# A change to a kernel

A Trainium2 kernel in raw Bass. Each change is traced through the code before it is run; then its result is given, and at the end why.

## The inputs

From the reference program:

~~~python
D_MODEL = 1024
BATCH = 1
SEQ = 256
DEPTH = 2
DEC_BATCH = 8
DEC_SEQ = 1
PAST_LEN = 2048
PAGE_SIZE = 128
S5_WIDTH = D_MODEL // 2
S5_GROUP = 16
S5_GROUPS = S5_WIDTH // S5_GROUP
S5_STATE = 64
GDN_HEAD_DIM = 128
GDN_WIDTH = D_MODEL // 2
GDN_HEADS = GDN_WIDTH // GDN_HEAD_DIM
GDN_CONV = 4
GDN_CHUNK = 64
QKV_WIDTH = 3 * GDN_WIDTH
D_FF = (7 * D_MODEL) // 2
N_EXPERTS = 8
TOP_K = 2
N_DENSE = (DEPTH + 1) // 2
N_MOE = DEPTH // 2
N_MOD = 6
NORM_EPS = 1e-6
L2_EPS = 1e-6
IN_SIZES = (S5_WIDTH, QKV_WIDTH, GDN_WIDTH, GDN_HEADS, GDN_HEADS, D_MODEL, D_MODEL)
IN_COLS = S5_WIDTH + QKV_WIDTH + GDN_WIDTH + 2 * GDN_HEADS + 2 * D_MODEL
kernel_name = 'hybrid_s5_gdn_adaln_moe_step'
~~~

The reference program's inputs, by name, type and shape:

~~~text
x_prompt: float32 [1, 256, 1024]
x_sample: float32 [8, 1, 1024]
c_prompt: float32 [1, 1024]
c_sample: float32 [8, 1024]
state_s5_re: float32 [2, 8, 32, 64]
state_s5_im: float32 [2, 8, 32, 64]
state_gdn: float32 [2, 8, 4, 128, 128]
state_conv: float32 [2, 8, 3, 1536]
g_mix: float32 [2, 1024]
g_ffn: float32 [2, 1024]
g_final: float32 [1024]
w_ada: float32 [2, 1024, 6144]
b_ada: float32 [2, 6144]
w_in: float32 [2, 1024, 4616]
s5_lambda_re: float32 [2, 32, 64]
s5_lambda_im: float32 [2, 32, 64]
s5_log_dt: float32 [2, 32]
s5_b_re: float32 [2, 32, 64, 16]
s5_b_im: float32 [2, 32, 64, 16]
s5_c_re: float32 [2, 32, 16, 64]
s5_c_im: float32 [2, 32, 16, 64]
s5_d: float32 [2, 512]
w_s5_glu: float32 [2, 512, 2048]
gdn_conv_w: float32 [2, 4, 1536]
gdn_a_log: float32 [2, 4]
gdn_dt_bias: float32 [2, 4]
gdn_norm_w: float32 [2, 128]
w_gdn_out: float32 [2, 512, 1024]
w_out: float32 [2, 1024, 1024]
w_ffn_gate_up: float32 [1, 1024, 7168]
w_ffn_down: float32 [1, 3584, 1024]
w_router: float32 [1, 1024, 8]
b_router: float32 [1, 8]
w_exp_gate_up: float32 [1, 8, 1024, 7168]
w_exp_down: float32 [1, 8, 3584, 1024]
~~~

## The kernel

This version passes the check below. Parts that the changes do not touch are left out, as marked.

~~~python
import math
from contextlib import ExitStack
import numpy as np
import concourse.bass as bass
from concourse import mybir
ALU = mybir.AluOpType
ACT = mybir.ActivationFunctionType
AX = mybir.AxisListType
F32 = mybir.dt.float32
F32R = mybir.dt.float32r
I32 = mybir.dt.int32
P = 128
D = 1024
SEQ = 256
NB = 8
N = SEQ + NB
KD = D // P
DEPTH = 2
S5W = D // 2
# ... lines 20 to 24 left out
QT = 3 * NH
TAPS = 4
HALF = SEQ // 2
NC = SEQ // HALF
FF = 7 * D // 2
FT = FF // P
NE = 8
CAP = 128
PASSES = -(-N // CAP)
# ... lines 34 to 37 left out
ADA_T = 6 * D // P
# ... lines 39 to 54 left out
CH = 512
# ... lines 56 to 58 left out
for _n, _w in (("g_mix", KD), ("g_ffn", KD), ("b_ada", ADA_T), ("s5_d", UT), ("conv_w", TAPS * QT), ("gdn_w", 1),
               ("lam_re", JT), ("lam_im", JT), ("log_dt", JT), ("a_log", NH), ("dt_bias", NH), ("g_final", KD),
               ("b_router", NE), ("quad", 4)):
# ... lines 62 to 66 left out
def trunk_program(nc, x_in, c_in, cols_in, masks_in, iota_in, sel_in, bpk_in, cpk_in, bt_in, s5s_in, gdn_in, conv_in,
                  wab_in, wr_in, w_in, y_out, s5_out, gdnp_out, gdns_out, conv_out):
    with ExitStack() as ctx:
        def sb(name, shape, dt=F32):
            return ctx.enter_context(nc.sbuf_tensor(name, shape, dt))
        sems = {}
        def sem(name):
            if name not in sems:
                sems[name] = ctx.enter_context(nc.semaphore(name))
            return sems[name]
        xT = sb("xT", [P, KD, N])
# ... lines 78 to 89 left out
        selw = sb("selw", [P, NE, NE])
        ones = sb("ones", [P, P])
        cT = sb("cT", [P, KD, 32])
        mods = sb("mods", [P, DEPTH, ADA_T, 1 + NB])
# ... lines 94 to 98 left out
        wr = sb("wr", [P, KD, NE])
# ... lines 100 to 102 left out
        tmp = sb("tmp", [P, 2, N])
        ssb = tmp[:, 1, :]
# ... lines 105 to 115 left out
        ini = sb("ini", [P, 4])
        rt = sb("rt", [P, 3, NE])
        rtx = sb("rtx", [P, 12, NE])
        pick = sb("pick", [P, 2, 3, NE + 2])
        cnt = sb("cnt", [1, 1], I32)
        ywt = sb("ywt", [P, 1])
        bank = [ctx.enter_context(nc.psum_tensor(f"bank{b}", [P, 512], F32)) for b in range(8)]
# ... lines 123 to 151 left out
        xsq = cv[:, 0:KD, :]
        mats = {}
        for i, names in enumerate(("decT vn", "dec y", "ln vb", "lnT", "att", "e", "eT", "p", "pT", "kbg nwT", "kg", "qg")):
# ... lines 155 to 163 left out
        sg = tmp
# ... lines 165 to 169 left out
        gsplit = [(over(f"ghi{i}", [P, SLOT * P], a, b), over(f"glo{i}", [P, SLOT * P], c, e))
                  for i, (a, b, c, e) in enumerate(pairs)]
        hth, htl = over("hth", [P, 3, D], slab_at, 0), over("htl", [P, 3, D], where(bpk), 0)
        acc = cv[:, 0:KD, :]
# ... lines 174 to 179 left out
        yh = over("yh", [P, D], arena_at, at_e + 4 * CH)
        yl = over("yl", [P, D], slab_at, QT * (3 + N) + KD * N + 4)
        dcT = over("dcT", [P, N], arena_at, at_e + 4 * CH + D)
        dsel = over("dsel", [P, 3, PAIR], arena_at, at_e + 4 * CH + D + N)
        dw = ar(at_e + 4 * CH + D + N + 3 * PAIR, 3, CAP)
        iota = ar(at_e + 4 * CH + D + N + 3 * PAIR + 3 * CAP, PASSES * CAP)
        def col(l, name, i=0, w=None):
            at, width = COLS[name]
            return cols[:, l, at + i:at + i + (width - i if w is None else w)]
# ... lines 189 to 192 left out
        def open_bank(pe, name, readers=1):
# ... lines 194 to 199 left out
            return bank[b]
        def filled(eng, name):
            b, n, _ = group[name]
            eng.wait_ge(full[b], n)
            return bank[b]
# ... lines 205 to 235 left out
        count = {}
        def then(eng, ins, name):
            count[name] = count.get(name, 0) + 1
            ins.then_inc(sem(name), 1)
            eng.wait_ge(sem(name), count[name])
        def takes(eng, ins, name):
            gives(ins, name)
            b, _, n = group[name]
            eng.wait_ge(free[b], n)
        LOADS = ("x", "c", "cols", "masks", "iota", "sel", "s5s", "conv0", "wab", "wr")
        for b in range(8):
            sem(f"full{b}")
        ld = {n: sem(f"in_{n}") for n in LOADS}
        block = ctx.enter_context(nc.Block())
        WARM = {("ffn", 0): 11, ("mix", 1): 7, ("ffn", 1): 12}
        TURN = 6
        LAG = SPL - 1
# ... lines 253 to 258 stand in the diff
            return b[:, :].rearrange("p (a b) -> p a b", b=PAIR)
        def rounds_of(eng, body):
# ... lines 261 to 267 stand in the diff
                with eng.Fori(1, PASSES) as a:
                    body.begin(a * (NE + 1), a * (NP + 1), a)
# ... lines 270 to 276 stand in the diff
        def turned_after(m):
            return [c for c in range(NCH) if m == KD * (c + 1) + TURN + SPL]
        Y_AFTER = [7, 11, 15]
        def out_at(l, i):
            return (MIX1_END if l else MIX0_END) - OUT_S + i
        def units(step):
            steps = list(UNITS)
            at = sum(UNITS[s] for s in steps[:steps.index(step)])
            return range(at, at + UNITS[step])
        def ada_ends(l):
            n = len(ADA_IN[l])
            return [2 * -(-ADA_S * (i + 1) // (2 * n)) - 1 for i in range(n)]
        def count_rms(tag):
            return {("mix", 0): 1, ("ffn", 0): 2, ("mix", 1): 3, ("ffn", 1): 4, ("end", 0): 5}[tag]
        @block.tensor
        def _(pe):
            def rms(tag):
                if tag == ("mix", 0):
                    pe.wait_ge(sem("ones_done"), 1)
                ps = open_bank(pe, ("rms",) + tag)
                for k in range(KD):
                    pe.wait_ge(sem("sq_done"), KD * (count_rms(tag) - 1) + k + 1)
                    ins = pe.matmul(ps[:, 0:N], ones[:, :], xsq[:, k, :], start=k == 0, stop=k == KD - 1)
# ... lines 300 to 302 left out
                if tag in WARM:
                    name = ("warm",) + tag
                    ps = open_bank(pe, name, 0)
                    for i in range(WARM[tag]):
                        ins = pe.matmul(ps[:, 0:N], ones[:, :], xT[:, i % KD, :], start=True, stop=True)
# ... lines 308 to 323 left out
            def bu(l, i):
                ps = [open_bank(pe, ("bu", l, 2 * i + h)) for h in range(2)]
                for slot in range(2):
                    if slot:
                        pe.wait_ge(sem("bu_half"), 2 * (UT * l + i + 1))
                    for c in range(2):
                        for odd, w in ((0, abk), (1, bpk)):
                            for h in range(2):
                                a = 32 * (2 * slot + h)
                                o = (2 * slot + c) * HALF
                                ins = pe.matmul(ps[h][:, o:o + HALF], w[a:a + 32, i, c, :],
                                                uT[a:a + 32, i, odd:SEQ:2], start=odd == 0, stop=odd == 1)
# ... lines 336 to 366 left out
            def ada_slots(n):
                for _ in range(n):
# ... lines 369 to 372 left out
                    for jj in range(2):
# ... lines 374 to 376 left out
                        ins = pe.matmul(bank[7][32 * j:32 * j + 32, :], cT[:, at // 2, :],
# ... lines 378 to 393 left out
            def mixer(l):
# ... lines 395 to 426 left out
                for j in range(1, S5_STEPS, 2):
# ... lines 428 to 434 left out
                    if j - 2 in ends:
                        ada_turn(*ADA_IN[l][ends.index(j - 2)])
                    if j in Y_AFTER:
                        s5_y(l, Y_AFTER.index(j))
# ... lines 439 to 462 left out
            def out_product(ps, i, b, xh, xl, first, last, begins, frees):
                hi, lo = gsplit[i % len(gsplit)]
                for n, (w, x) in enumerate(((hi, xh), (lo, xh), (hi, xl))):
# ... lines 466 to 508 left out
            def s5_y(l, i):
# ... lines 510 to 514 left out
                pe.matmul(ps[:, 0:SEQ:2], kbd[:, i, :], uT[:, i, 0:SEQ:2], start=True, stop=False)
                for c in range(2):
                    for jj in range(4):
                        j = 4 * i + jj
                        pe.matmul(ps[32 * jj:32 * jj + 32, 0:SEQ:2], cka[:, j, c, :], st[:, j % 8, c, 0:HALF],
                                  start=False, stop=c == 1)
                for c in range(2):
                    for jj in range(4):
                        j = 4 * i + jj
                        pe.matmul(ps[32 * jj:32 * jj + 32, 1:SEQ:2], ckk[:, j, c, :], st[:, j % 8, c, 1:1 + HALF],
                                  start=c == 0, stop=c == 1)
                for c in range(2):
                    for jj in range(4):
                        j = 4 * i + jj
                        ins = pe.matmul(ps[32 * jj:32 * jj + 32, SEQ:N], cpk[:, j, c, :], s5s[:, l, j, c, :],
# ... lines 530 to 540 left out
            def token_sums(name, squares, n):
                ps = open_bank(pe, name)
                for g in range(3):
                    m = P if g < 2 else NB
                    for i in range(n):
                        ins = pe.matmul(ps[0:m, n * g + i:n * g + i + 1], squares[:, i, P * g:P * g + m], ones[:, 0:1],
                                        start=True, stop=True)
                close(ins, name)
            def gdn(l, fill):
# ... lines 550 to 606 left out
                for s in range(3):
                    for c in range(NC):
                        taken(pe, ("p", l, c) if s == 0 else ("xT", l, s - 1, c))
                        pe.wait_ge(sem("lev_done"), NC * (3 * l + s) + c + 1)
                        batch4(("yl", l, s, c), one(at("eT", c), at("p", c)))
                    fill(f"yl{s}")
                    for c in range(NC):
                        taken(pe, ("yl", l, s, c))
                        if s < 2:
                            batch4(("x", l, s, c), one(at("pT", c), at("y", c)))
                        batch4(("xT", l, s, c), one(at("y", c), at("pT", c)))
                    fill(f"x{s}")
                for c in range(NC):
                    taken(pe, ("xT", l, 2, c))
# ... lines 621 to 649 left out
            def gdn_samples(l, fill):
# ... lines 651 to 658 left out
                close(pe.matmul(ps[:, 0:2 * hb], ones[0:NB, :], dg[:, :, :, :].rearrange("p a h b -> p (a h b)"),
                                start=True, stop=True), name)
                for h in range(NH):
# ... lines 662 to 666 left out
                    for b in range(NB):
                        i = h % 2 * NB + b
                        ins = pe.matmul(ps[:, 2 * i:2 * i + 2], s0[:, h * NB + b, :], cv[:, h:h + NH + 1:NH, SEQ + b],
# ... lines 670 to 674 left out
                close(pe.matmul(ps[:, 0:hb], ones[:, :], sx[:, 0, 0:hb], start=True, stop=True), name)
# ... lines 676 to 702 left out
            def split_product(o, part, xh, xl, first, last, begins):
                wh, wl = part(whi), part(wlo)
                for n, (w, x) in enumerate(((wh, xh), (wl, xh), (wh, xl))):
# ... lines 706 to 709 left out
            def dense():
                drained()
                BODY = 4 * RING
                with pe.Fori(0, UP_S // BODY) as it:
                    for s in range(BODY):
# ... lines 715 to 718 left out
                        for k in range(KD):
                            if s == 0:
                                pe.wait_ge(sem("hl_done"), k + 2)
                            ins = split_product(bank[2 * (f % 2) + half][:, 0:N],
# ... lines 723 to 726 left out
                for m in range(KD):
                    if m >= 2:
                        pe.wait_ge(sem("down_taken"), m - 1)
                    for k in range(FT):
# ... lines 731 to 736 left out
                        ins = split_product(bank[4 + m % 2][:, 0:N], lambda t: t[:, s % SPL, i * P:(i + 1) * P],
                                            ahi[:, k, :], alo[:, k, :], k == 0, k == FT - 1, i == 0)
                    ins.then_inc(sem("down_full"), 1)
                pe.wait_ge(sem("down_taken"), KD)
                stream.pos += FFN_S
            def experts_setup():
# ... lines 743 to 745 left out
                for k in range(KD):
                    pe.wait_ge(sem("h_act"), 2 * KD + k + 1)
                    for g in range(3):
                        m = P if g < 2 else NB
                        ins = pe.matmul(ps[g][0:m, 0:NE], hT[:, k, P * g:P * g + m], wr[:, k, :],
# ... lines 751 to 763 left out
                for g in range(4):
                    m = P if g != 2 else NB
                    o = ps[0:m, 8 * g:8 * g + 8]
                    for a in range(min(g, 3)):
                        ka = P if a < 2 else NB
                        ins = pe.matmul(o, ones[0:ka, 0:m], rt[0:ka, a, :], start=a == 0, stop=g == 3 and a == 2)
# ... lines 770 to 773 left out
            class Experts:
                def gather(self, i, pg, sets=2):
                    if i == 0:
                        pe.wait_ge(sem("dsel_done"), pg * 1 + 1)
                    if i >= sets:
                        pe.wait_ge(sem("gh_done"), pg * 4 + (i - sets + 1))
                        pe.wait_ge(sem("gl_done"), pg * 4 + (i - sets + 1))
                    for m in (2 * i, 2 * i + 1):
                        for part, src in enumerate((hth, htl)):
                            for t in range(3):
                                ins = pe.matmul(bank[2 * (i % sets) + part][:, PAIR * (m % 2):PAIR * (m % 2) + PAIR],
                                                src[:, t, m * P:(m + 1) * P], dsel[:, t, :], start=t == 0, stop=t == 2)
                    ins.then_inc(sem("gather_full"), 1)
                def combine(self, m, g):
                    if m == 0:
                        pe.wait_ge(sem("ye_done"), g * 2 + 2)
                    pe.wait_ge(sem("down_taken"), g * KD + (KD + m - 1))
                    pe.matmul(bank[4 + m % 2][:, 0:N], yh[:, m * P:(m + 1) * P], dcT[:, :], start=True, stop=False)
                    pe.matmul(bank[4 + m % 2][:, 0:N], yl[:, m * P:(m + 1) * P], dcT[:, :],
                              start=False, stop=True).then_inc(sem("down_full"), 1)
# ... lines 794 to 802 stand in the diff
                base = FFN_S
                if sub == 0:
                    pe.wait_ge(sem("gh_done"), pg * 4 + 4)
                    pe.wait_ge(sem("gl_done"), pg * 4 + 4)
                mine = slice(CAP * sub, CAP * sub + CAP)
                def turn(c):
                    pe.wait_ge(sem("act_done"), q * NCH + (FT + 1 + c + 1))
                    if c == 0:
                        pe.wait_ge(sem("dcT_done"), q * 1 + 1)
                    if c >= 2:
                        pe.wait_ge(sem("turned_done"), q * NCH + (c - 1))
                    for t in range(CH // P):
                        ins = pe.transpose(bank[4 + c % 2][:, CAP * t:CAP * t + CAP], erow[0:CAP, c % 2, t * P:(t + 1) * P],
                                           ident[0:CAP, 0:CAP])
                    ins.then_inc(sem("turned_full"), 1)
                for s in range(UP_S):
                    c, k = s // KD, s % KD
                    pe.wait_ge(sem("lo_done"), q * FFN_S + (base + s + 1))
# ... lines 821 to 823 left out
                    o = [bank[2 * (c % 2) + half][0:CAP, :] for half in range(2)]
                    for n, (x, part) in enumerate(((gh, 0), (gh, 1), (gl, 0))):
                        for half in range(2):
                            ins = pe.matmul(o[half], x[:, k, mine], w[part][:, CH * half:CH * half + CH],
# ... lines 828 to 836 left out
                    if s == DCT:
                        pe.wait_ge(sem("dw_done"), g * 3 + 3)
                        pe.wait_ge(sem("down_taken"), g * KD + 2 * KD - 1)
                        for t in range(3):
                            m = P if t < 2 else NB
                            ins = pe.transpose(bank[4][0:CAP, P * t:P * t + m], dw[0:m, t, :], ident[0:m, 0:m])
                        ins.then_inc(sem("dcT_full"), 1)
                for s in range(DOWN_S):
# ... lines 845 to 849 left out
                    for n, (x, part) in enumerate(((eh, 0), (eh, 1), (el, 0))):
                        for half in range(2):
                            ins = pe.matmul(bank[6 + half][0:CAP, :], x[:, s, :], w[part][:, CH * half:CH * half + CH],
                                            start=s == 0 and n == 0, stop=s == FT - 1 and n == 2)
                            if n == 0 and half == 0:
                                ins.then_inc(sem("spl_used"), 1)
                            if s == FT - 1 and n == 2:
                                ins.then_inc(sem("ye_full"), 1)
                    if s == TURN:
                        turn(NCH - 1)
                    if sub and UP_S + s in GATHER:
                        self.gather(GATHER.index(UP_S + s), pg + 1)
            mixer(0)
            rms(("ffn", 0))
            dense()
            mixer(1)
            rms(("ffn", 1))
            experts_setup()
            rounds_of(pe, Experts())
            for k in range(KD):
                pe.wait_ge(sem("sq_done"), KD * (count_rms(("end", 0)) - 1) + k + 1)
                ins = pe.matmul(bank[0][:, 0:N], ones[:, :], xsq[:, k, :], start=k == 0, stop=k == KD - 1)
            ins.then_inc(sem("end_full"), 1)
        @block.sync
        def _(sp):
            def segment(n0, n1, before, gone, each):
                def load(n, at=None):
                    sp.dma_start(ring[:, n % RING, :], w_in[n if at is None else at]).then_inc(landed[n % RING], 16)
                for n in range(n0, n0 + RING):
                    before(n - RING)
                    load(n)
                whole = (n1 - n0 - RING) // RING
                with sp.Fori(0, whole) as i:
                    for r in range(RING):
                        sp.wait_ge(sem(gone), i * RING + (each + r + 1))
                        load(n0 + RING + r, i * RING + (n0 + RING + r))
                for n in range(n0 + RING * (whole + 1), n1):
                    sp.wait_ge(sem(gone), each + n - n0 - RING + 1)
                    load(n)
            def mixer_slot(l, n0, n1):
                def wait(n):
                    if n == n1 - 1:
                        filled(sp, ("wo", l, KD - 1))
                    else:
                        sp.wait_ge(used, (MIX0_END - 1) * l + n - n0 + 1)
# ... lines 895 to 921 left out
            for e in range(1, NE):
# ... lines 923 to 925 left out
            with sp.If(most > CAP):
                with sp.Fori(1, PASSES) as a:
                    with sp.Fori(0, NE) as e:
                        expert_weights(a * NE + e, e, 0, FFN_S)
# ... lines 930 to 934 left out
        def _(act):
            act.dma_start(cT[:, :, :], c_in).then_inc(ld["c"], 16)
            act.dma_start(cols[:, :, :], cols_in).then_inc(ld["cols"], 16)
            act.dma_start(xT[:, :, :], x_in).then_inc(ld["x"], 16)
            act.dma_start(masks[:, :, :], masks_in).then_inc(ld["masks"], 16)
            act.wait_ge(sem("ones_done"), 1)
            act.activation(rstd[:, 0:1], ones[:, 0:1], ACT.Silu)
# ... lines 942 to 944 left out
            def squares(done=None, n=0):
                for k in range(KD):
                    if done:
                        act.wait_ge(sem(done), n + k + 1)
                    act.activation(xsq[:, k, :], xT[:, k, :], ACT.Square).then_inc(sem("sq_done"), 1)
            def root_next():
                act.activation(ini[:, 0:1], ones[:, 0:1], ACT.Sqrt)
# ... lines 952 to 954 left out
            def shift(l, at, n):
                for k in range(KD):
                    act.wait_ge(sem("h_scaled"), KD * ((0, 2, 3)[n]) + k + 1)
                    act.activation(hT[:, k, 0:SEQ], hT[:, k, 0:SEQ], ACT.Identity,
                                   bias=mods[:, l, at + k, 0:1]).then_inc(sem("h_act"), 1)
            def ada_copy(n):
# ... lines 961 to 963 left out
                act.activation(adas[:, :], bank[7][:, :], ACT.Copy).then_inc(sem("ada_copied"), 1)
            def unit(l, u):
# ... lines 966 to 968 left out
                else:
# ... lines 970 to 974 left out
                    gives(act.activation(tmp[:, m % 2, :], ps[:, 0:N], ACT.Sigmoid), name)
            def mixer(l):
# ... lines 977 to 980 left out
                squares("x_ffn" if l else None)
# ... lines 982 to 986 left out
                for m in range(UT + S5_STEPS):
# ... lines 988 to 998 left out
                    if UT <= m < UT + QT:
                        taken(act, name)
                        act.activation(cv[:, m - UT, 0:SEQ], raw[:, m - UT, 0:SEQ], ACT.Copy,
# ... lines 1002 to 1018 left out
                    if m >= UT and m - UT in ada_ends(l):
                        ada_copy(ADAS.index(ADA_IN[l][ada_ends(l).index(m - UT)]) + 1)
# ... lines 1021 to 1057 left out
                for s in range(3):
                    if s:
                        fill(f"x{s - 1}")
                    for c in range(NC):
                        name = ("yl", l, s, c)
                        ps = filled(act, name)
                        gives(act.activation(mats["y"][c], ps[:, :].rearrange("p (h t) -> p h t", h=NH), ACT.Copy), name)
                    fill(f"yl{s}")
# ... lines 1066 to 1084 left out
                ada_copy(ADAS.index(ADA_LATE[l]) + 1)
# ... lines 1086 to 1108 left out
            def outward(l):
# ... lines 1110 to 1113 left out
                for i, (k0, k1) in enumerate(((0, 1), (1, 3), (3, 5))):
# ... lines 1115 to 1133 left out
            act.activation(hh[:, :, SEQ:N], hT[:, :, SEQ:N], ACT.Copy).then_inc(sem("hh_done"), 1)
            for k in range(KD):
                act.wait_ge(sem("h_scaled"), KD + k + 1)
                act.activation(hh[:, k, 0:SEQ], hT[:, k, 0:SEQ], ACT.Identity,
                               bias=mods[:, 0, 24 + k, 0:1]).then_inc(sem("hh_done"), 1)
# ... lines 1139 to 1143 left out
            def dense_tile(it, f):
                act.wait_ge(sem("up_full"), it * (BODY // 2) + (f + 1))
                act.wait_ge(sem("act_done"), it * (BODY // 2) + (f + 1))
                act.activation(sg[:, f % 2, :], bank[2 * (f % 2)][:, 0:N], ACT.Silu).then_inc(sem("silu_done"), 1)
# ... lines 1148 to 1163 left out
            for k in range(KD):
                act.wait_ge(sem("x_mix"), KD + k + 1)
                act.activation(xsq[:, k, :], xT[:, k, :], ACT.Square).then_inc(sem("sq_done"), 1)
# ... lines 1167 to 1173 left out
            act.activation(ini[:, 1:2], ones[:, 0:1], ACT.Exp)
# ... lines 1175 to 1178 left out
                for half in range(2):
                    name = ("ht", g, half)
                    ps = filled(act, name)
                    gives(act.activation(hth[0:m, g, 512 * half:512 * half + 512], ps[0:m, :], ACT.Copy), name)
            act.wait_ge(sem("sel_done"), 1)
            act.activation(rtx[:, 6:9, :], rtx[:, 6:9, :], ACT.Exp).then_inc(sem("rexp_done"), 1)
            class Experts:
                def gathered(self, i, pg, sets=2):
                    act.wait_ge(sem("gather_full"), pg * 4 + (i + 1))
                    act.activation(gh[:, 2 * i:2 * i + 2, :], both(bank[2 * (i % sets)]),
                                   ACT.Copy).then_inc(sem("gh_done"), 1)
                def rows(self, g):
                    act.wait_ge(sem("ywt_done"), g + 1)
                    for half in range(2):
                        act.wait_ge(sem("ye_full"), g * 2 + (half + 1))
                        act.activation(yh[:, 512 * half:512 * half + 512], bank[6 + half][:, :], ACT.Copy,
                                       scale=ywt[:, 0:1]).then_inc(sem("yh_done"), 1)
# ... lines 1196 to 1203 stand in the diff
                for m in range(FFN_S):
                    n = MIX1_END + m
                    if not (a is None and e == 0 and m < LAG):
                        high(n % RING, q * (16 * FFN_S // RING) + 16 * (n // RING + 1), m, q * FFN_S + (FFN_S + m + 1))
                    for c in silu_after(m):
                        act.wait_ge(sem("up_full"), q * NCH + (FT + c + 1))
                        act.wait_ge(sem("act_done"), q * NCH + (FT + 1 + c - 1))
                        act.activation(srow[0:CAP, c % 2, :], bank[2 * (c % 2)][0:CAP, :],
                                       ACT.Silu).then_inc(sem("silu_done"), 1)
                    for c in turned_after(m):
                        act.wait_ge(sem("turned_full"), q * NCH + (c + 1))
                        act.activation(eh[:, 4 * c:4 * c + 4, :],
                                       bank[4 + c % 2][:, 0:4 * CAP].rearrange("p (a b) -> p a b", b=CAP),
                                       ACT.Copy).then_inc(sem("eh_done"), 1)
                    if m == ROWS:
                        self.rows(g)
                    if sub and m - LAG in GATHER:
                        self.gathered(GATHER.index(m - LAG), pg + 1)
            rounds_of(act, Experts())
            root_next()
            squares("x_ffn", KD)
            root(5)
        @block.vector
        def _(v):
            def d(ins):
                then(v, ins, "v")
            def bc(ap, shape):
                return ap.broadcast_to(shape)
            def mean_root(ps, n, width):
                return v.tensor_scalar(ssb[:, :], ps[:, 0:N], 1.0 / width, EPS, ALU.mult, ALU.add)
            state = {"norms": 0}
            def inverse_root(l, which):
# ... lines 1236 to 1239 left out
                takes(v, mean_root(ps, n, D), name)
                v.tensor_copy(ini[:, 3:4], ssb[:, 0:1]).then_inc(sem("ss_done"), 1)
                v.wait_ge(sem("root_done"), n + 1)
                d(v.reciprocal(rstd[:, :], rstd[:, :]))
            def norm(l, which, g, at, after=None):
                mod = mods[:, l]
# ... lines 1246 to 1249 left out
                hs = hT[:, :, SEQ:N]
                d(v.tensor_tensor(hs, xT[:, :, SEQ:N], bc(rstd[:, None, SEQ:N], [P, KD, NB]), ALU.mult))
                d(v.tensor_tensor(hs, hs, mod[:, at + 8:at + 16, 1:1 + NB], ALU.mult))
                v.tensor_tensor(hs, hs, mod[:, at:at + 8, 1:1 + NB], ALU.add).then_inc(sem("h_smp"), 1)
                for k in range(KD):
                    v.scalar_tensor_tensor(hT[:, k, 0:SEQ], xT[:, k, 0:SEQ], mod[:, at + 8 + k, 0:1], rstd[:, 0:SEQ],
# ... lines 1256 to 1262 left out
            def ts(o, a, s1, s2, op0, op1=ALU.bypass):
                if s2 is None:
# ... lines 1265 to 1283 left out
            def ada_mod(l, rd):
                name = ("adt", l, rd)
                ps = filled(v, name)[:, :].rearrange("p (t j x) -> p j t x", t=4, j=4)[:, :, :, 0:1 + NB]
                o = mods[:, l, 16 * rd:16 * rd + 16, :].rearrange("p (j t) b -> p j t b", t=4)
# ... lines 1288 to 1391 left out
            def s5_direct(l):
# ... lines 1393 to 1397 left out
                v.tensor_copy(ini[:, 3:4], kbd[:, 0, 0:1]).then_inc(sem("kbd_done"), 1)
            def s5_masked(l):
                for m in range(UT):
                    taken(v, ("in", l, m))
                v.tensor_tensor(mu.rearrange("p (u a b) -> p u a b", a=4, b=NB),
                                bc(uT[:, :, None, SEQ:N], [P, UT, 4, NB]),
# ... lines 1404 to 1461 left out
            def conv_tile(l, i):
                taken(v, ("in", l, UT + i))
                w = lambda t: col(l, "conv_w", QT * t + i, 1)
                o = cv[:, i, 0:SEQ]
                v.wait_ge(sem("tap_done"), QT * l + i + 1)
                for t in range(1, TAPS):
                    d(v.scalar_tensor_tensor(o, raw[:, i, t:t + SEQ], w(t), o, ALU.mult, ALU.add))
            def conv_samples(l):
                W = [P, QT, NB]
                wv = lambda t: bc(col(l, "conv_w", QT * t, QT)[:, :, None], W)
                o = cv[:, :, SEQ:N]
# ... lines 1473 to 1476 left out
                for t in range(1, TAPS):
                    src = conv0[:, l, :, :, t] if t < 3 else raw[:, :, 3 + SEQ:3 + N]
                    tt(e, src, wv(t), ALU.mult)
# ... lines 1480 to 1483 left out
                d(v.tensor_copy(cvo[:, :, 0, :], raw[:, :, SEQ:SEQ + 3]))
                d(v.tensor_copy(cvo[:, :, 1:1 + NB, 0:2], conv0[:, l, :, :, 1:3]))
                v.tensor_copy(cvo[:, :, 1:1 + NB, 2], raw[:, :, 3 + SEQ:3 + N]).then_inc(sem("cvo_done"), 1)
# ... lines 1487 to 1509 left out
            def qk_sums(l):
# ... lines 1511 to 1519 left out
                v.tensor_copy(ini[:, 3:4], qn[:, 0:1]).then_inc(sem("nrm_ss"), 1)
# ... lines 1521 to 1531 left out
            def samples_in(l):
                name = ("rs", l)
                ps = filled(v, name)[:, 0:2 * NH * NB].rearrange("p (h b) -> p h b", b=NB)
                x = cv[:, 0:2 * NH, SEQ:N]
# ... lines 1536 to 1540 left out
                q, k = (cv[:, NH * i:NH * i + NH, SEQ:N] for i in range(2))
# ... lines 1542 to 1545 left out
            def gdn(l, fill):
# ... lines 1547 to 1558 left out
                v.tensor_copy(ini[:, 3:4], gd[:, 8, 0:1]).then_inc(sem("gdx_done"), 1)
# ... lines 1560 to 1571 left out
                for c in range(NC):
# ... lines 1573 to 1579 left out
                    v.tensor_copy(ini[:, 3:4], mats["ln"][c][:, 0, 0:1]).then_inc(sem("ln_done"), 1)
# ... lines 1581 to 1615 left out
                for s in range(3):
# ... lines 1617 to 1619 left out
                    for c in range(NC):
                        filled(v, ("xT", l, s, c))
                        for n, m in (("p", "x"), ("pT", "xT"))[s == 2:]:
# ... lines 1623 to 1635 left out
            def gdn_samples(l, fill):
                hb = NH * NB
                vv = cv[:, 2 * NH:3 * NH, SEQ:N]
# ... lines 1639 to 1658 left out
                v.tensor_tensor(oT[:, :, SEQ:N], r(o), r(t), ALU.add).then_inc(sem("os_done"), 1)
# ... lines 1660 to 1665 left out
                v.tensor_copy(ini[:, 3:4], eg[:, 0:1]).then_inc(sem("vm_done"), 1)
# ... lines 1667 to 1681 left out
            def output_sums(l):
# ... lines 1683 to 1686 left out
                v.tensor_copy(ini[:, 3:4], qn[:, 0:1]).then_inc(sem("on_ss"), 1)
# ... lines 1688 to 1690 left out
            def gdn_output(l):
# ... lines 1692 to 1698 left out
                o = oT[:, :, SEQ:N]
                takes(v, v.tensor_tensor(o, o, ps, ALU.mult), name)
                v.tensor_copy(ini[:, 3:4], oT[:, 0, 0:1]).then_inc(sem("o_done"), 1)
            def unit(l, u):
# ... lines 1703 to 1709 left out
                v.tensor_tensor(ga, ga, tmp[:, m % 2, :], ALU.mult).then_inc(sem("glu_done"), 1)
            def mixer(l):
# ... lines 1712 to 1744 left out
                for j in range(S5_STEPS):
# ... lines 1746 to 1756 left out
                    if j % 2 and j - 2 in ends:
                        ada_mod(*ADA_IN[l][ends.index(j - 2)])
                    if j in Y_AFTER:
                        s5_output(l, Y_AFTER.index(j))
# ... lines 1761 to 1764 left out
                v.tensor_copy(ini[:, 3:4], s_pr[:, 0, 0:1]).then_inc(sem("sp_done"), 1)
# ... lines 1766 to 1779 left out
                for m in range(KD):
                    residual(lambda m: (filled(v, ("wo", l, m)), lambda ins: gives(ins, ("wo", l, m))), 16, "x_mix",
                             mods[:, l], [m])
# ... lines 1783 to 1786 left out
            def residual(src, at, done, mod, tiles=range(KD)):
                for m in tiles:
                    ps, mark = src(m)
                    e = tmp[:, 0, 0:NB]
                    d(v.tensor_tensor(e, ps[:, SEQ:N], mod[:, at + m, 1:1 + NB], ALU.mult))
                    d(v.tensor_tensor(xT[:, m, SEQ:N], xT[:, m, SEQ:N], e, ALU.add))
                    ins = v.scalar_tensor_tensor(xT[:, m, 0:SEQ], ps[:, 0:SEQ], mod[:, at + m, 0:1], xT[:, m, 0:SEQ],
                                                 ALU.mult, ALU.add)
                    mark(ins)
                    v.tensor_copy(ini[:, 3:4], mod[:, at + m, 0:1]).then_inc(sem(done), 1)
            def s5_output(l, i):
# ... lines 1798 to 1801 left out
                v.tensor_copy(ini[:, 3:4], uT[:, i, 0:1]).then_inc(sem("y_sum"), 1)
            def route():
# ... lines 1804 to 1806 left out
                for g in range(3):
                    m = P if g < 2 else NB
                    name = ("rl", g)
                    takes(v, v.tensor_tensor(lg[0:m, g], filled(v, name)[0:m, 0:NE], br[0:m], ALU.add), name)
                v.wait_ge(ld["sel"], 16)
                W = [P, 3, NE, NE]
                before, same = ar(at_e, 3, NE, NE), ar(at_e + CH, 3, NE, NE)
# ... lines 1814 to 1821 left out
                v.tensor_tensor(rtx[:, 6:9, :], lg, bc(rtx[:, 9, 0:3, None], [P, 3, NE]),
# ... lines 1823 to 1832 left out
                ps = filled(v, name)[:, 0:32].rearrange("p (g e) -> p g e", e=NE)
# ... lines 1834 to 1839 left out
                v.tensor_copy(pick[:, 0, :, 0:NE], pos).then_inc(sem("cnt_done"), 1)
                v.wait_ge(ld["iota"], 16)
                v.wait_ge(sem("cnt_done"), 1)
            def route_weights():
# ... lines 1844 to 1848 left out
                tt(cw, cw, bc(rtx[:, 9, 0:3, None], [P, 3, NE]), ALU.mult)
                d(v.tensor_copy(pick[:, 1, :, 0:NE], cw))
            class Experts:
                def columns(self, m, a):
                    return iota[0:m, 0:CAP] if a is None else iota[0:m, bass.ds(a * CAP, CAP)]
# ... lines 1854 to 1860 left out
                    for t in range(3):
                        m = P if t < 2 else NB
                        for s in range(2):
                            p1 = pick[0:m, 0, t, bass.ds(e + s, 1)]
                            ins = v.tensor_scalar(dsel[0:m, t, CAP * s:CAP * s + CAP], self.columns(m, a), p1, None,
                                                  ALU.is_equal)
                    ins.then_inc(sem("dsel_done"), 1)
                def gathered(self, i, pg, sets=2):
                    v.wait_ge(sem("gather_full"), pg * 4 + (i + 1))
                    v.tensor_copy(gl[:, 2 * i:2 * i + 2, :], both(bank[2 * (i % sets) + 1])).then_inc(sem("gl_done"), 1)
                def rows(self, g):
                    for half in range(2):
                        i = slice(512 * half, 512 * half + 512)
                        v.wait_ge(sem("yh_done"), g * 2 + (half + 1))
                        v.scalar_tensor_tensor(yl[:, i], bank[6 + half][:, :], ywt[:, 0:1], yh[:, i].bitcast(F32),
                                               ALU.mult, ALU.subtract).then_inc(sem("ye_done"), 1)
                def add(self, m, g):
                    v.wait_ge(sem("down_full"), g * KD + (KD + m + 1))
# ... lines 1879 to 1884 stand in the diff
                    v.memset(ywt[:, :], 0.0).then_inc(sem("ywt_done"), 1)
                    for half in range(2):
                        v.memset(bank[6 + half][0:CAP, :], 0.0).then_inc(sem("ye_full"), 1)
# ... lines 1888 to 1898 stand in the diff
            def expert(self, q, g, pg, e, sub, a):
                for m in range(FFN_S):
                    if not (a is None and e == 0 and m < LAG):
                        low(m, q * FFN_S + (FFN_S + m + 1))
                    for c in silu_after(m):
                        v.wait_ge(sem("silu_done"), q * NCH + (FT + c + 1))
                        v.tensor_tensor(erow[0:CAP, c % 2, :], srow[0:CAP, c % 2, :], bank[2 * (c % 2) + 1][0:CAP, :],
                                        ALU.mult).then_inc(sem("act_done"), 1)
                    for c in turned_after(m):
                        v.wait_ge(sem("eh_done"), q * NCH + (c + 1))
                        i = slice(4 * c, 4 * c + 4)
                        v.tensor_tensor(el[:, i, :], four(bank[4 + c % 2]), eh[:, i, :].bitcast(F32),
                                        ALU.subtract).then_inc(sem("turned_done"), 1)
                    if m == ROWS + 1:
                        self.rows(g)
                    if m == DCT + LAG:
                        v.wait_ge(sem("dcT_full"), q * 1 + 1)
                        v.tensor_reduce(ywt[:, 0:1], bank[4][:, 0:N], AX.X, ALU.max).then_inc(sem("ywt_done"), 1)
# ... lines 1917 to 1922 stand in the diff
                            self.choose(e + 1, a)
                    if sub and m - LAG in GATHER:
                        self.gathered(GATHER.index(m - LAG), pg + 1)
            v.memset(ones[:, :], 1.0).then_inc(sem("ones_done"), 1)
            v.wait_ge(ld["masks"], 16)
            mixer(0)
            def low(m, count):
                v.wait_ge(sem("hi_done"), count)
                v.tensor_tensor(wlo[:, m % SPL, :], ring[:, (low.base + m) % RING, :], whi[:, m % SPL, :].bitcast(F32),
                                ALU.subtract).then_inc(sem("lo_done"), 1)
            low.base = MIX0_END
            def hidden_low(k):
                v.wait_ge(sem("hh_done"), k + 2)
                v.wait_ge(sem("h_scaled"), KD + k + 1)
                v.scalar_tensor_tensor(hl[:, k, 0:SEQ], hT[:, k, 0:SEQ], mods[:, 0, 24 + k, 0:1],
                                       hh[:, k, 0:SEQ].bitcast(F32), ALU.add, ALU.subtract).then_inc(sem("hl_done"), 1)
            def hidden(k):
                if k == 0:
                    v.wait_ge(sem("hh_done"), 1)
                    v.tensor_tensor(hl[:, :, SEQ:N], hT[:, :, SEQ:N], hh[:, :, SEQ:N].bitcast(F32),
# ... lines 1943 to 1945 left out
            v.tensor_copy(ini[:, 2:3], rstd[:, 0:1]).then_inc(sem("act_done"), 1)
# ... lines 1947 to 1952 left out
            def dense_tile(it, f):
                v.wait_ge(sem("silu_done"), it * (BODY // 2) + (f + 1))
                v.tensor_tensor(sg[:, f % 2, :], sg[:, f % 2, :], bank[2 * (f % 2) + 1][:, 0:N],
# ... lines 1956 to 1966 left out
            def down(m):
                v.wait_ge(sem("down_full"), m + 1)
                return bank[4 + m % 2], lambda ins: ins.then_inc(sem("down_taken"), 1)
            done = 0
            for s in range(UP_S + LAG, FFN_S):
# ... lines 1972 to 1975 left out
                    s5_decay(1)
                if s == UP_S + 12:
                    s5_angle(1)
                if s == UP_S + 15:
                    s5_rotation(1)
                if s == UP_S + 18:
                    s5_factor(1)
                if s == UP_S + 21:
                    s5_gain(1)
                if s == UP_S + 24:
                    s5_gain_imag(1)
                while done < KD and (FT * (done + 1) - 1) // SLOT + SPL <= s - UP_S:
                    residual(down, 40, "x_ffn", mods[:, 0], [done])
                    done += 1
            residual(down, 40, "x_ffn", mods[:, 0], range(done, KD))
            low.base = MIX1_END
            mixer(1)
# ... lines 1993 to 2001 stand in the diff
            v.wait_ge(sem("root_done"), 5)
            d(v.reciprocal(rstd[:, :], rstd[:, :]))
            for k in range(KD):
                v.scalar_tensor_tensor(hT[:, k, :], xT[:, k, :], col(0, "g_final", k, 1), rstd[:, :],
                                       ALU.mult, ALU.mult).then_inc(sem("y_done"), 1)
        @block.gpsimd
        def _(pool):
            def p(ins):
                then(pool, ins, "p")
            def tables(l):
                pool.wait_ge(sem("rot_done"), l + 1)
                cd, sd, t1, t2 = (pw[:, i, :] for i in range(4))
                p(pool.tensor_copy(cd, sm[:, 5, :]))
                p(pool.tensor_copy(sd, sm[:, 6, :]))
                def double():
                    p(pool.tensor_tensor(t1, cd, cd, ALU.mult))
                    p(pool.tensor_tensor(t2, sd, sd, ALU.mult))
                    p(pool.tensor_tensor(sd, sd, cd, ALU.mult))
                    p(pool.tensor_tensor(cd, t1, t2, ALU.subtract))
# ... lines 2021 to 2039 left out
            def layer(l):
                if l:
                    pool.wait_ge(sem("x_ffn"), KD)
# ... lines 2043 to 2063 left out
                for h in range(NH):
                    filled(pool, ("skq", l, h // 2))
                    part, eg = s0[:, NB * h:NB * h + NB, :], rowb[:, 0, NB * h:NB * h + NB, None]
                    pool.tensor_tensor(part, part, eg.broadcast_to([P, NB, P]), ALU.mult).then_inc(sem("s0_dec"), 1)
# ... lines 2068 to 2085 left out
            p(pool.memset(dcT[:, :].bitcast(F32), 0.0))
            p(pool.memset(dsel[:, 2, :].bitcast(F32), 0.0))
            pool.memset(acc, 0.0).then_inc(sem("pad_done"), 1)
# ... lines 2089 to 2105 left out
def _const():
# ... lines 2107 to 2115 left out
    iota = np.broadcast_to(np.arange(PASSES * CAP, dtype=np.float32), (P, PASSES * CAP)).copy()
    sel = np.broadcast_to((np.arange(NE)[None, :] < np.arange(NE)[:, None]).astype(np.float32), (P, NE, NE)).copy()
    return masks, iota, sel
def layouts(i):
# ... lines 2120 to 2139 left out
    for part, (bn, cn) in enumerate((("s5_b_re", "s5_c_re"), ("s5_b_im", "s5_c_im"))):
        b = i[bn].reshape(DEPTH, UT, 4, 2, ST, C5)
        cc = i[cn].reshape(DEPTH, JT, 2, C5, ST)
        for g in range(2):
            bpk[:, :, :, g, :, part, g, :] = b[:, :, :, g].transpose(0, 1, 2, 4, 3)
            cpk[:, g, :, :, part, g, :] = cc[:, :, g].transpose(0, 3, 1, 2)
            bt[:, g, :, :, part, g, :] = i[bn].reshape(DEPTH, JT, 2, ST, C5)[:, :, g].transpose(0, 2, 1, 3)
# ... lines 2147 to 2153 left out
    wr = i["w_router"][0].reshape(KD, P, NE).transpose(1, 0, 2)
# ... lines 2155 to 2176 left out
    for e in range(NE):
        parts += [i["w_exp_gate_up"][0, e].reshape(KD, P, 2, NCH, CH).transpose(3, 0, 1, 2, 4).reshape(UP_S, P, 2 * CH),
                  i["w_exp_down"][0, e].reshape(DOWN_S, P, D)]
# ... lines 2180 to 2185 left out
def kernel(**inputs):
# ... lines 2187 to 2198 left out
    y = r["out_y"].transpose(2, 1, 0).reshape(N, D)
# ... lines 2200 to 2203 left out
    out = (y[None, :SEQ], y[SEQ:, None], s5[:, 0, :1], s5[:, 1, :1], gp, cv[:, :1], s5[:, 0, 1:], s5[:, 1, 1:], gs,
           cv[:, 1:])
    return tuple(np.ascontiguousarray(a) for a in out)
~~~

## The check

Each version is built for the chip and then run in the instruction-level simulator with its race detector on. The run must end, and the outputs must be finite and agree with the reference within bounds. A version can fail by a data race, a semaphore race, a deadlock, NaN or inf, wrong values, a read of memory that it has not written, or a refusal by the build. The simulator fills memory that was never written with NaN and refuses most reads of bytes that still belong to an earlier tile.

## Change 1, to the kernel above

~~~diff
--- before.py
+++ after.py
@@ -253,6 +253,8 @@
         ROWS = 2
         COMBINE = range(3, 11)
         DCT = 11
+        LAST = (0, 1, 2, 3, 5, 6, 7, 0)
+        EARLY = range(24, 24 + 4 * KD, 4)
         GATHER = range(UP_S + 6, UP_S + 14, 2)
         NP = NE // 2
         def both(b):
@@ -261,7 +263,7 @@
             body.begin(0, 0, None)
             for e in range(NE):
                 body(e, e, e // 2, e, e % 2, None)
-            body.end(NE)
+            body.finish(NE)
             eng.wait_ge(sem("cnt_done"), 1)
             most = eng.value_load(cnt[0:1, 0:1])
             with eng.If(most > CAP):
@@ -270,7 +272,8 @@
                     with eng.Fori(0, NP) as i:
                         for s in range(2):
                             body(a * NE + i * 2 + s, a * (NE + 1) + i * 2 + s, a * (NP + 1) + i, i * 2 + s, s, a)
-                    body.end(a * (NE + 1) + NE)
+                    body.end(a * (NE + 1) + NE, a)
+                body.spilled()
         ADAS = [(0, 0)] + ADA_IN[0] + [ADA_LATE[0]] + ADA_IN[1] + [ADA_LATE[1]]
         def silu_after(m):
             return [c for c in range(NCH) if m == KD * (c + 1) + SPL - 1]
@@ -794,9 +797,28 @@
                 def begin(self, g, pg, a):
                     for i in range(4):
                         self.gather(i, pg, 3 if a is None else 2)
-                def end(self, g):
+                def end(self, g, a):
                     for m in range(KD):
                         self.combine(m, g)
+                def finish(self, g):
+                    for t, (n0, n1) in enumerate(((SEQ, N), (0, SEQ))):
+                        for m in range(KD):
+                            if t == 0 and m % 4 == 0:
+                                pe.wait_ge(sem("ye_done"), g * 2 + m // 4 + 1)
+                            if t:
+                                if m == KD - 1:
+                                    pe.wait_ge(sem("x_ffn"), KD + 1)
+                                o = bank[LAST[m]][:, 0:SEQ]
+                            else:
+                                o = bank[4][:, NB * m:NB * m + NB]
+                            for i, part in enumerate((yh, yl)):
+                                ins = pe.matmul(o, part[:, m * P:(m + 1) * P], dcT[:, n0:n1], start=i == 0, stop=i == 1)
+                            if t:
+                                ins.then_inc(sem("down_full"), 1)
+                        if t == 0:
+                            ins.then_inc(sem("smp_full"), 1)
+                def spilled(self):
+                    pass
                 def __call__(self, q, g, pg, e, sub, a):
                     expert(self, q, g, pg, sub)
             def expert(self, q, g, pg, sub):
@@ -1196,8 +1218,12 @@
                 def begin(self, g, pg, a):
                     for i in range(4):
                         self.gathered(i, pg, 3 if a is None else 2)
-                def end(self, g):
+                def end(self, g, a):
                     self.rows(g)
+                def finish(self, g):
+                    self.rows(g)
+                def spilled(self):
+                    act.wait_ge(sem("x_spill"), (KD + 2) * (PASSES - 1))
                 def __call__(self, q, g, pg, e, sub, a):
                     expert(self, q, g, pg, e, sub, a)
             def expert(self, q, g, pg, e, sub, a):
@@ -1879,6 +1905,9 @@
                     v.tensor_tensor(acc[:, m, :], acc[:, m, :], bank[4 + m % 2][:, 0:N],
                                     ALU.add).then_inc(sem("down_taken"), 1)
                 def begin(self, g, pg, a):
+                    if a is not None:
+                        v.memset(acc, 0.0).then_inc(sem("acc_zero"), 1)
+                        v.wait_ge(sem("acc_zero"), a)
                     self.choose(0, a)
                     for i in range(4):
                         self.gathered(i, pg, 3 if a is None else 2)
@@ -1888,11 +1917,43 @@
                     if a is None:
                         route_weights()
                     self.weigh(0, a)
-                def end(self, g):
+                def end(self, g, a):
                     self.rows(g)
                     for m in range(KD):
                         self.add(m, g)
                     v.wait_ge(sem("down_taken"), g * KD + 2 * KD)
+                    xs, e, gate = self.samples()
+                    v.tensor_tensor(e, acc[:, :, SEQ:N], gate, ALU.mult).then_inc(sem("x_spill"), 1)
+                    v.wait_ge(sem("x_spill"), a * (KD + 2) - (KD + 1))
+                    v.tensor_tensor(xs, xs, e, ALU.add).then_inc(sem("x_spill"), 1)
+                    for k in range(KD):
+                        self.onto(k, acc[:, k, 0:SEQ]).then_inc(sem("x_spill"), 1)
+                    v.wait_ge(sem("x_spill"), a * (KD + 2))
+                def samples(self):
+                    e = tmp[:, 0, 0:KD * NB].rearrange("p (k b) -> p k b", b=NB)
+                    return xT[:, :, SEQ:N], e, mods[:, 1, 40:40 + KD, 1:1 + NB]
+                def onto(self, k, src):
+                    return v.scalar_tensor_tensor(xT[:, k, 0:SEQ], src, mods[:, 1, 40 + k, 0:1], xT[:, k, 0:SEQ],
+                                                  ALU.mult, ALU.add)
+                def early(self, k):
+                    if k == 0:
+                        xs, e, gate = self.samples()
+                        d(v.tensor_tensor(e, acc[:, :, SEQ:N], gate, ALU.mult))
+                        d(v.tensor_tensor(xs, xs, e, ALU.add))
+                    d(self.onto(k, acc[:, k, 0:SEQ]))
+                def finish(self, g):
+                    self.rows(g)
+                    xs, e, gate = self.samples()
+                    v.wait_ge(sem("smp_full"), 1)
+                    d(v.tensor_tensor(e, bank[4][:, 0:KD * NB].rearrange("p (k b) -> p k b", b=NB), gate, ALU.mult))
+                    d(v.tensor_tensor(xs, xs, e, ALU.add))
+                    for k in range(KD):
+                        v.wait_ge(sem("down_full"), g * KD + (KD + k + 1))
+                        self.onto(k, bank[LAST[k]][:, 0:SEQ]).then_inc(sem("x_ffn"), 1)
+                    v.wait_ge(sem("x_ffn"), 2 * KD)
+                    v.tensor_copy(ini[:, 3:4], e[:, 0, 0:1]).then_inc(sem("down_taken"), KD)
+                def spilled(self):
+                    pass
                 def __call__(self, q, g, pg, e, sub, a):
                     expert(self, q, g, pg, e, sub, a)
             four = lambda b: b[:, 0:4 * CAP].rearrange("p (a b) -> p a b", b=CAP)
@@ -1917,6 +1978,8 @@
                         v.tensor_scalar(dcT[:, :], bank[4][:, 0:N], 0.0, None, ALU.is_gt).then_inc(sem("dcT_done"), 1)
                     if m - LAG in COMBINE:
                         self.add(m - LAG - COMBINE[0], g)
+                    if a is None and e == NE - 1 and m in EARLY:
+                        self.early(EARLY.index(m))
                     if m == UP_S:
                         self.weigh(e + 1, a)
                         if sub:
@@ -1993,9 +2056,6 @@
             norm(1, "ffn", "g_ffn", 24)
             route()
             rounds_of(v, Experts())
-            def summed(m):
-                return acc[:, m, :], lambda ins: None
-            residual(summed, 40, "x_ffn", mods[:, 1])
             v.wait_ge(sem("end_full"), 1)
             d(mean_root(bank[0], 4, D))
             v.tensor_copy(ini[:, 3:4], ssb[:, 0:1]).then_inc(sem("ss_done"), 1)
~~~

### Trace

1. Hunks, in order.
 - Constants: `LAST = (0, 1, 2, 3, 5, 6, 7, 0)` (bank numbers) and `EARLY = range(24, 56, 4)`.
 - `rounds_of`: pass 0 ends with `body.finish(NE)`, the overflow passes with `body.end(g, a)`, then `body.spilled()` inside the If.
 - PE: `finish` writes bank 4 columns 0..63, then banks LAST; it waits on `ye_done` and `x_ffn`, and increments `smp_full` and `down_full`.
 - ACT: `end`, `finish`, and `spilled`, which waits for `x_spill`.
 - Vector `begin`: `acc` memset in overflow passes, `acc_zero`.
 - Vector `end`, `samples`, `onto`, `early`, `finish`: xT, tmp row 0, acc, banks, `x_spill`, `x_ffn`, `down_taken`.
 - Vector expert loop: calls `early`.
 - Vector tail: the `residual(summed, ...)` call is removed.

2. Constants. N=264, PASSES=3, KD=8, NCH=7, UP_S=56, FT=28, FFN_S=84. EARLY is 24, 28, ..., 52, so eight indices 0..7, all inside the 84 steps.

3. Does `early` see all of experts 0..6 in acc? In expert 7, `add` runs at m = LAG+3 .. LAG+10. SPL is not printed, but LAG+10 < 24 needs only SPL < 15. The eighth add has no direct wait by Vector: PE's DCT wait is for g*8+15 = 71, one short of 72. PE and the split pipeline supply later orderings, because `low` waits on `hi_done`, and PE waits on `lo_done` from a later Vector instruction. The whi reuse wait that would close this loop is in left-out lines, so this point is not settled by printed lines alone. At c=1, `act_done` at m=16+LAG follows the last add, but its consumer's return path is partly left out as well. No fault is shown here.

4. The arithmetic. `early(0)` multiplies acc samples [P,8,8] by mods[:,1,40:48,1:9] into tmp and adds to xT, each under `d`. Then `onto(k)` gives xT + gate·acc. `finish` adds gate·(expert 7). The sum equals the old residual. In passes 1 and 2, acc is cleared first, so nothing is counted twice.

5. Counters into `finish(8)`. `ye_full` and `ye_done`: 2 from begin plus 2 per expert gives 18 = 8·2+2. PE waits 17 at m=0 (yh/yl columns 0..511, m=0..3) and 18 at m=4. `yh_done` precedes each `ye_done`. `dcT` is expert 7's, and `dcT_done` was awaited in `turn(0)`. `down_full`: the base before finish is 72, and Vector waits 73..80 for PE's eight increments. These close.

6. Are the destination banks free at `finish`? Bank 4 was last read for turn c=6 by ACT (`eh_done`, awaited by Vector) and by Vector before `rows(8)`; `ye_done` 17 covers both. Banks 0..3 were last read by `gathered` for the extra pair at m = LAG+62 .. LAG+68; ACT's part comes before its `yh_done`, Vector's before its `ye_done`. Banks 6 and 7 were read by `rows(8)`, covered by 18. The t=0 matmuls write only bank 4 while bank 7 may still be read. Each t=0 start/stop pair finishes before the next start clears the bank's bits, which the Trainium skill's PSUM page says leaves the data alone. Closed.

7. Bank 0 is used twice, by m=0 and m=7. Before m=7: `if m == KD - 1: pe.wait_ge(sem("x_ffn"), KD + 1)`. `x_ffn` stands at 8 from layer 0, and `onto(0)` makes it 9 after reading bank 0. So m=7 writes safely. No cycle: Vector gets `smp_full` and `down_full` 73 without needing m=7.

8. What frees bank 0 after m=7? Its reader is Vector's `self.onto(7, bank[0])`, which waits `down_full` 80 and then raises `x_ffn` to 16. PE's next instructions on the common path are `wait_ge(cnt_done, 1)` (reached during routing), the value load, the untaken If, and then:
`pe.wait_ge(sem("sq_done"), KD * (count_rms(("end", 0)) - 1) + k + 1)` with k=0: 33;
`pe.matmul(bank[0][:, 0:N], ones, xsq[:, 0, :], start=True, ...)`.
Who gives `sq_done` 33? ACT's `squares("x_ffn", KD)` at k=0: `act.wait_ge(sem("x_ffn"), 9)`, then the Square with its increment. `x_ffn` = 9 follows `onto(0)` alone. `onto(1)` to `onto(7)` may all be outstanding.

9. Following it by hand. Banks 1, 2, 3, 5, 6, 7 are filled without waiting for Vector. `onto(0)` finishes, `x_ffn`=9. Two things wake: PE's m=7 product into bank 0, and ACT's square 0 (after `root_next`). Vector still has six full `scalar_tensor_tensor` operations before it reads bank 0 for k=7. PE finishes m=7 (`down_full` 80), falls through the If, gets `sq_done` 33 and starts the sum of squares in bank 0 columns 0..263. `onto(7)` reads columns 0..255. PE has no wait for `x_ffn` 16 or `down_taken` before that write; only `sq_done` 40 at k=7 carries `x_ffn` 16. The k=0 matmul and the `onto(7)` read are unordered. The printed tail has no line between `rounds_of(pe, Experts())` and this loop.

10. Did the old code have this? Its final residual read `acc` in SBUF, so bank 0 had no late Vector reader. Having Vector's `onto` read the last product straight out of PSUM, for m=7 from bank 0, created the hazard. By the Trainium skill's PSUM page, a PE write and a Vector read in one bank and quadrant must be kept apart by a semaphore; the chip does not arbitrate.

11. Overflow passes. `x_spill` waits: a=1 gives 1 and 10, a=2 gives 11 and 20; ACT waits 10·2 = 20. `acc_zero` reaches a. PE's gather into bank 0 waits `dsel_done` 6, raised after `finish`, so it is ordered there. xsq aliases acc, but ACT's squares follow `spilled`. Closed.

12. `then_inc(sem("down_taken"), KD)` raises 72 to 80, which matches g=9's base. The Trainium skill gives compute increments as 1; whether a Vector increment of 8 is refused is not shown by any printed line. It is a possible build refusal, weaker than step 9. Operands are legal: `onto` and the sample product each take one PSUM tensor.

13. Weighing. The certain fault is bank 0: PE's closing sum of squares may overwrite expert 7's m=7 product before or while Vector reads it. No chain of semaphores orders the two on the path without overflow. Wrong values could follow, but the race detector should meet the unordered pair first. The increment by 8 ranks second. The forecast is a data race.

Verdict before the run: it fails with a data race (chance of passing: 8 in 100).

### Result

The version failed with a data race.

~~~text
PsumBankConflict: PSUM bank conflict (core 0): PE WRITE(bank0) and the earlier DVE READ(bank0) both use PSUM bank 0, partitions 0-31, and nothing orders them: the earlier instruction is DVE instruction #2182 and engine PE is only synchronized with DVE instructions through #2175.
Prior Instruction I-24836 : DVE TensorScalarPtr wait:S[down_full]>=80 out=[dt.float32@xT_set+1848:[[2112, 128], [1, 256]]] in=[dt.float32@bank0_set:[[512, 128], [1, 256]], dt.float32@mods_set+855:[[864, 128], [1, 1]], dt.float32@xT_set+1848:[[2112, 128], [1, 256]]] op0=AluOpType.mult reverse0=False op1=AluOpType.add reverse1=False apply_transpose=False is_tensor_scalar_addr=False is_scalar_tensor_tensor=True is_tensor_tensor_scan=False negate_second_output=False  update:S[x_ffn]++1
Current Instruction I-13002 :  PE Matmult wait:S[sq_done]>=33 out=[dt.float32@bank0_set:[[512, 128], [1, 264]]] in=[dt.float32@slab_set+3204:[[6372, 128], [1, 264]], dt.float32@ones_set:[[128, 128], [1, 128]]] start_tensor_calc=True stop_tensor_calc=False tile_size=(128, 128) tile_position=(0, 0) 
~~~

## Trying a fix

Steps 8 and 9 found this fault. DVE instruction #2182, I-24836, is `self.onto(7, bank[0])`, waiting for `down_full` 80; PE's I-13002 is the closing k=0 matmul, whose `sq_done` 33 orders it only behind #2175. It needs `x_ffn` 16 first.

~~~diff
--- before.py
+++ after.py
@@ -889,4 +889,5 @@
             experts_setup()
             rounds_of(pe, Experts())
+            pe.wait_ge(sem("x_ffn"), 2 * KD)
             for k in range(KD):
                 pe.wait_ge(sem("sq_done"), KD * (count_rms(("end", 0)) - 1) + k + 1)
~~~

`x_ffn` reaches 16 only when `onto(7)` has read bank 0, so the closing sum starts after that read. Vector needs nothing from PE beyond `down_full` 80 to get there, so no cycle forms, and overflow passes leave `x_ffn` at 16. Banks of the closing sum have no other late reader. The run already passed `finish`, so the remaining risk is a fault in the unchanged tail or in the values. Chance of passing: 90 in 100.

The patched version passed the check.

The run confirms that nothing else in the version fails the check, though the patched version was not run on a chip. The added wait gives up the overlap of the closing products for k=0 to 6 with the later `onto` calls. Another place to mend is the bank of that sum and of `mean_root`: bank 4 is read before `onto(0)`, and `sq_done` 33 already follows `onto(0)`.

## Why change 1 failed

The deciding rule is from the Trainium skill's page "PSUM — Partial Sum Buffer": a PE write and a Vector read of one bank and quadrant need a semaphore between them. Before the change, the residual read `acc` in SBUF, so bank 0 had no such late reader.

On a chip. The chip does not arbitrate, so a collision or an overwritten product would harm it too (not run).

The trace in hindsight. The forecast was right, and steps 8 and 9 decided it; both hold. One detail of step 5 is false, with no effect on the verdict: `begin` raises only `ye_full`. The 18 of `ye_done` is 16 from the `rows` calls of the eight experts and 2 from the `rows` call in `finish`. Step 3 rested on left-out lines (`SPL`, the `whi` reuse wait) and was left open. The patched version keeps that code and passed, so the checker saw no race there. It also keeps step 12's `then_inc(sem("down_taken"), KD)`, so the build accepts the increment of 8. The failed run did not take the overflow passes of step 11: in them PE would have waited for `dsel_done` 6, raised after `finish`, while the message has PE synchronized only through #2175.

To carry over. When a result moves from SBUF to being read straight out of PSUM, find the next access by another engine to each of those banks in the same quadrants, here a PE write, and check that some chain of waits orders it after the last Vector read there, not only after the first tile's.
